# A change to a kernel

A Trainium2 kernel in Tile for eight cores. Each change is traced through the code before it is run; then its result is given, and at the end why.

## The inputs

From the reference program:

~~~python
D_MODEL = 1024
BATCH = 1
SEQ = 2048
DEPTH = 1
CHUNK = 64
Q_BLOCK = 128
EPS = 1e-6
D_MIX = D_MODEL
M_HEADS = 4
M_WIDTH = D_MIX // 2
M_HEAD_DIM = M_WIDTH // M_HEADS
CONV_WIDTH = 4
A_HEADS = 4
A_WIDTH = D_MIX - M_WIDTH
A_HEAD_DIM = A_WIDTH // A_HEADS
A_QK_DIM = A_HEAD_DIM // 2
IN_SIZES = (2 * M_WIDTH, M_WIDTH, M_WIDTH, M_HEADS, M_HEADS, A_WIDTH, A_WIDTH, A_WIDTH)
IN_COLS = sum(IN_SIZES)
IN_SPLITS = tuple(int(s) for s in np.cumsum(IN_SIZES)[:-1])
N_GROUPS = 4
EXPERTS_PER_GROUP = 8
N_EXPERTS = N_GROUPS * EXPERTS_PER_GROUP
TOP_K = 2
D_EXPERT = D_MODEL // 2
MOE_BLOCK = 256
kernel_name = 'hymba_mlstm_diffattn_hmoe_block'
_drawn_inputs = setup_float32
def setup_float32(seed: int = 0) -> dict:
    key = jax.random.key(0)
    ks = jax.random.split(key, 24)
    nrm = jax.random.normal
    f32 = jnp.float32
    L = DEPTH
    gain = lambda k, n: 1.0 + 0.01 * nrm(k, (L, n), f32)
    return {
        'x': nrm(ks[0], (BATCH, SEQ, D_MODEL), f32),
        'norm1_w': gain(ks[1], D_MODEL),
        'w_in': nrm(ks[2], (L, D_MODEL, IN_COLS), f32) * D_MODEL ** -0.5,
        'b_igate': 0.1 * nrm(ks[3], (L, M_HEADS), f32),
        'b_fgate': jnp.linspace(3.0, 6.0, M_HEADS, dtype=f32)[None, :] + 0.1 * nrm(ks[4], (L, M_HEADS), f32),
        'conv_w': nrm(ks[5], (L, CONV_WIDTH, 2 * M_WIDTH), f32) * CONV_WIDTH ** -0.5,
        'conv_b': 0.01 * nrm(ks[6], (L, 2 * M_WIDTH), f32),
        'm_norm_w': gain(ks[7], M_HEAD_DIM),
        'q_norm_w': gain(ks[8], A_QK_DIM),
        'k_norm_w': gain(ks[9], A_QK_DIM),
        'lambda_q1': 0.1 * nrm(ks[10], (L, A_QK_DIM), f32),
        'lambda_k1': 0.1 * nrm(ks[11], (L, A_QK_DIM), f32),
        'lambda_q2': 0.1 * nrm(ks[12], (L, A_QK_DIM), f32),
        'lambda_k2': 0.1 * nrm(ks[13], (L, A_QK_DIM), f32),
        'a_norm_w': gain(ks[14], A_HEAD_DIM),
        'w_out': nrm(ks[15], (L, D_MIX, D_MODEL), f32) * D_MIX ** -0.5,
        'norm2_w': gain(ks[16], D_MODEL),
        'w_group': nrm(ks[17], (L, D_MODEL, N_GROUPS), f32) * D_MODEL ** -0.5,
        'b_group': 0.01 * nrm(ks[18], (L, N_GROUPS), f32),
        'w_expert': nrm(ks[19], (L, D_MODEL, N_EXPERTS), f32) * D_MODEL ** -0.5,
        'b_expert': 0.01 * nrm(ks[20], (L, N_EXPERTS), f32),
        'w_gate': nrm(ks[21], (L, N_EXPERTS, D_MODEL, D_EXPERT), f32) * D_MODEL ** -0.5,
        'w_up': nrm(ks[22], (L, N_EXPERTS, D_MODEL, D_EXPERT), f32) * D_MODEL ** -0.5,
        'w_down': nrm(ks[23], (L, N_EXPERTS, D_EXPERT, D_MODEL), f32) * D_EXPERT ** -0.5,
    }
def setup_float32(seed=0):
    import zlib
    import numpy as np
    out = dict(_drawn_inputs(seed))
    spreads = {}
    factors = {'b_igate': 64.0,
     'conv_b': 4.506,
     'm_norm_w': 3.869,
     'q_norm_w': 5.106,
     'k_norm_w': 4.231,
     'lambda_q1': 5.857,
     'a_norm_w': 4.498,
     'norm2_w': 3.208,
     'b_group': 5.835,
     'b_expert': 4.807}
    for name, (base, spread) in spreads.items():
        noise = np.random.default_rng([zlib.crc32(name.encode()), seed]).standard_normal(out[name].shape)
        drawn = base * np.exp(spread * noise) if base else spread * noise
        out[name] = __import__('jax').numpy.asarray(drawn.astype(out[name].dtype))
    for name, factor in factors.items():
        out[name] = (out[name] * factor).astype(out[name].dtype)
    return out
def setup_inputs():
    return {k: jnp.asarray(v).astype(jnp.bfloat16) for k, v in setup_float32(0).items()}
~~~

## The kernel

This version passes the check below. Parts that the changes do not touch are left out, as marked.

~~~python
import math
from contextlib import ExitStack
import concourse.bass as bass
from concourse import mybir
A = mybir.AluOpType
AF = mybir.ActivationFunctionType
AX = mybir.AxisListType
F32 = mybir.dt.float32
BF = mybir.dt.bfloat16
F16 = mybir.dt.float16
I32 = mybir.dt.int32
U32 = mybir.dt.uint32
GROUPS = [list(range(8))]
# ... lines 14 to 19 left out
def kernel(tc, ins, outs):
    nc = tc.nc
    V, S, G, T = nc.vector, nc.scalar, nc.gpsimd, nc.tensor
# ... lines 23 to 30 left out
    xall = [nc.dram_tensor(f"xall{a}", [1024, 1024], BF, kind="Internal") for a in range(2)]
    pc = [nc.dram_tensor(f"pc{a}", [1024, 1024], BF, kind="Internal") for a in range(2)]
    es = ExitStack()
    with es:
        per = es.enter_context(tc.sbuf_pool(name="per", bufs=1))
        ps = es.enter_context(tc.psum_pool(name="ps", bufs=2))
        sm = es.enter_context(tc.sbuf_pool(name="sm", bufs=2))
        def pst(tag, shape, dt=F32):
            return ps.tile(shape, dt, name="ps_" + tag, tag=tag)
# ... lines 40 to 44 left out
        identh = per.tile([128, 128], F16, name="identh")
# ... lines 46 to 57 left out
        mrow = per.tile([1, 2, 128], F16, name="mrow")
# ... lines 59 to 74 left out
        pB = esB.enter_context(tc.sbuf_pool(name="pB", bufs=1, side="right"))
        esP = ExitStack()
        pP = esP.enter_context(tc.sbuf_pool(name="pP", bufs=1))
        pb2 = esP.enter_context(tc.sbuf_pool(name="pb2", bufs=2))
# ... lines 79 to 87 left out
        vr = per.tile([28, 128], BF, name="vr")
        dma(out=vr[0:8, :], in_=ins["norm1_w"][0].rearrange("(k p) -> k p", p=128))
        wv = ins["w_in"][0].rearrange("(k p) n -> p k n", p=128)
        wA = pP.tile([128, 8, 386], BF, name="wA")
        wG = pP.tile([128, 8, 8], BF, name="wG")
        wB = pP.tile([128, 8, 256], BF, name="wB")
        dma(out=wA[:, :, 0:64], in_=wv[:, :, bass.ds(pid * 64 + 2056, 64)])
        dma(out=wA[:, :, 64:128], in_=wv[:, :, bass.ds(pid * 64 + 2568, 64)])
        dma(out=wG[:], in_=wv[:, :, 2048:2056])
        dma(out=wA[:, :, 130:258], in_=wv[:, :, bass.ds(head * 128 + 3080, 128)])
        dma(out=wA[:, :, 258:322], in_=wv[:, :, bass.ds(pid * 64 + 1024, 64)])
        dma(out=wA[:, :, 322:386], in_=wv[:, :, bass.ds(pid * 64 + 1536, 64)])
# ... lines 100 to 103 left out
        bqk = pP.tile([128, 2, 64], BF, name="bqk")
# ... lines 105 to 115 left out
        bgt = per.tile([128, 2, 4], BF, name="bgt")
        dma(out=bgt[:, 0, :], in_=ins["b_igate"][0].partition_broadcast(128))
        dma(out=bgt[:, 1, :], in_=ins["b_fgate"][0].partition_broadcast(128))
        lamv = pP.tile([128, 4, 64], BF, name="lamv")
        for k, nme in enumerate(["lambda_q1", "lambda_k1", "lambda_q2", "lambda_k2"]):
            dma(out=lamv[:, k, :], in_=ins[nme][0].partition_broadcast(128))
        brb = per.tile([128, 36], BF, name="brb")
        dma(out=brb[:, 0:4], in_=ins["b_group"][0].partition_broadcast(128))
        dma(out=brb[:, 4:36], in_=ins["b_expert"][0].partition_broadcast(128))
        w2b = per.tile([128, 1024], BF, name="w2b")
        dma(out=w2b[:], in_=ins["norm2_w"][0].partition_broadcast(128))
        wrb = per.tile([128, 8, 36], BF, name="wrb")
        dma(out=wrb[:, :, 0:4], in_=ins["w_group"][0].rearrange("(k p) n -> p k n", p=128))
        dma(out=wrb[:, :, 4:36], in_=ins["w_expert"][0].rearrange("(k p) n -> p k n", p=128))
        xo = per.tile([128, 2, 1024], BF, name="xo")
# ... lines 131 to 133 left out
        def load_expert(pool, g, which="gu"):
            for nme, key, dct in (("g", "w_gate", eg), ("u", "w_up", eu)):
                if nme in which:
                    t = pool.tile([128, 8, 512], BF, name=f"e{nme}{g}")
                    dma(out=t[:], in_=ins[key][0][bass.ds(pid + 8 * g, 1)].rearrange("e (k p) f -> p (e k) f", p=128))
                    dct[g] = t
        def load_down(pool, g):
            td = pool.tile([128, 4, 1024], BF, name=f"ed{g}")
            dma(out=td[:], in_=ins["w_down"][0][bass.ds(pid + 8 * g, 1)].rearrange("e (k p) f -> p (e k) f", p=128))
            ed[g] = td
        x1 = [per.tile([128, 1024], F32, name=f"x1{a}") for a in range(2)]
        zt = x1[0][:, 0:512].bitcast(BF)
        V.memset(x1[0][:, 0:512], 0.0)
        vc = per.tile([128, 28], F32, name="vc")
        pv = pst("tp", [128, 28], BF)
        T.transpose(pv[:, 0:8], vr[0:8, :], identb[0:8, 0:8])
        V.tensor_copy(vc[:, 0:8], pv[:, 0:8])
        w1s = per.tile([128, 8], F32, name="w1s")
        V.tensor_scalar(out=w1s[:], in0=vc[:, 0:8], scalar1=32.0, scalar2=None, op0=A.mult)
        cw = per.tile([128, 10], F32, name="cw")
        wan = per.tile([128, 1], F32, name="wan")
        wqk = pP.tile([128, 64], F32, name="wqk")
        lp = pP.tile([128, 2, 64], F32, name="lp")
        lsum = per.tile([128, 2], F32, name="lsum")
        lexp = per.tile([128, 2], F32, name="lexp")
        neglam = per.tile([128, 1], F32, name="neglam")
        gb = per.tile([128, 2], F32, name="gb")
        brt = per.tile([128, 36], F32, name="brt")
        wr = per.tile([128, 8, 36], F32, name="wr")
        def small_vectors():
            pv = pst("tp", [128, 28], BF)
# ... lines 165 to 171 left out
            V.tensor_reduce(out=lsum[:], in_=lp[:], axis=AX.X, op=A.add)
            S.activation(out=lexp[:], in_=lsum[:], func=AF.Exp)
            V.scalar_tensor_tensor(out=neglam[:], in0=lexp[:, 1:2], scalar=-(0.8 - 0.6), in1=lexp[:, 0:1], op0=A.add, op1=A.subtract)
            V.tensor_copy(gb[:].unsqueeze(2), bgt[:, :, bass.ds(head, 1)])
            V.tensor_copy(brt[:], brb[:])
            for kt in range(8):
                G.tensor_scalar(out=wr[:, kt, :], in0=wrb[:, kt, :], scalar1=vc[:, 8 + kt:9 + kt], scalar2=None, op0=A.mult)
        oh8 = pP.tile([8, 4, 128], F16, name="oh8")
        oh8s = pP.tile([8, 4], F32, name="oh8s")
        V.tensor_reduce(out=oh8s[:], in_=identf[0:8, 0:8].rearrange("p (j h) -> p j h", h=2), axis=AX.X, op=A.add)
        V.tensor_copy(oh8[:], oh8s[:].unsqueeze(2).to_broadcast([8, 4, 128]))
        ss = pB.tile([128, 16], F32, name="ss")
        rs = pB.tile([128, 16], F32, name="rs")
        vx = pB.tile([128, 16, 129], F16, name="vx")
        mm = pB.tile([128, 16, 2, 65], F16, name="mm")
        gt = pB.tile([128, 16, 2], F32, name="gt")
        pre = [pP.tile([128, 3 + 2048], F16, name=f"pre{s}") for s in range(2)]
        qkT = [pB.tile([128, 2048], F16, name=f"qkT{s}") for s in range(2)]
        xT, QK, KB, QB, SD, rbs, qks, t4s = [], [], [], [], [], {}, {}, {}
        whi = pP.tile([128, 8, 386], F16, name="whi")
        wlo = pP.tile([128, 8, 130], F16, name="wlo")
        wB16 = pP.tile([128, 8, 256], F16, name="wB16")
        def stage_x(g):
            xTg = pb2.tile([128, 8, 512], BF, name="xT", tag="xT")
            xT.append(xTg)
            for j in range(4):
                i = 4 * g + j
                pt = pst("tp", [128, 8, 128], BF)
                for kt in range(8):
                    T.transpose(pt[:, kt, :], xts[i][:, kt * 128:(kt + 1) * 128], identb[:])
                (V.tensor_copy if j % 2 == 0 else S.copy)(xTg[:, :, j * 128:(j + 1) * 128], pt[:])
                junk = pb2.tile([128, 1024], BF, name="junk", tag="junk")
                S.activation(out=junk[:], in_=xts[i][:], func=AF.Square, accum_out=ss[:, i:i + 1])
            t4 = pb2.tile([128, 4], F32, name="t4", tag="t4", bufs=3)
# ... lines 206 to 208 left out
            rhl = pb2.tile([128, 4, 2], F16, name="rhl", tag="rhl")
# ... lines 210 to 212 left out
        def stage_proj(g):
            xTg = xT[g]
            qk = pb2.tile([128, 4, 130], F32, name="qk", tag="qk")
            qks[g] = qk
            for j in range(4):
                i = 4 * g + j
                pa = pst("mm", [128, 386])
                for kt in range(8):
                    lx = xTg[:, kt, j * 128:(j + 1) * 128]
                    if kt > 0:
                        T.matmul(pa[:, 0:130], lhsT=lx, rhs=wlo[:, kt, :], start=False, stop=False, skip_group_check=True)
                    T.matmul(pa[:], lhsT=lx, rhs=whi[:, kt, :], start=(kt == 0), stop=(kt == 7), skip_group_check=True)
                    if kt == 0:
                        T.matmul(pa[:, 0:130], lhsT=lx, rhs=wlo[:, kt, :], start=False, stop=False, skip_group_check=True)
                S.copy(qk[:, j, :], pa[:, 0:130])
                V.tensor_scalar(out=vx[:, i, 0:128], in0=pa[:, 130:258], scalar1=rs[:, i:i + 1], scalar2=None, op0=A.mult)
                V.tensor_scalar(out=mm[:, i, :, 0:64], in0=pa[:, 258:386].rearrange("p (a f) -> p a f", a=2), scalar1=rs[:, i:i + 1], scalar2=None, op0=A.mult)
            V.tensor_tensor(out=gt[:, 4 * g:4 * g + 4, :], in0=qk[:, :, 128:130], in1=rs[:, 4 * g:4 * g + 4].unsqueeze(2).to_broadcast([128, 4, 2]), op=A.mult)
        def stage_qk(g):
            qk = qks[g]
            qv = qk[:, :, 0:128].rearrange("p j (c f) -> p j c f", c=2)
            sq = pb2.tile([128, 4, 2, 64], F32, name="sq", tag="sq", bufs=1)
            S.activation(out=sq[:], in_=qv, func=AF.Square)
            s8 = pb2.tile([128, 8], F32, name="s8", tag="s8")
            V.tensor_reduce(out=s8[:], in_=sq[:].rearrange("p j c f -> p (j c) f"), axis=AX.X, op=A.add)
            e4 = pb2.tile([128, 4], F32, name="e4", tag="e4")
            V.tensor_scalar(out=e4[:], in0=t4s[g][:], scalar1=64 * EPS, scalar2=None, op0=A.mult)
            V.tensor_tensor(out=s8[:].rearrange("p (j c) -> p j c", c=2), in0=s8[:].rearrange("p (j c) -> p j c", c=2), in1=e4[:].unsqueeze(2).to_broadcast([128, 4, 2]), op=A.add)
            rn = pb2.tile([128, 8], F32, name="rn", tag="rn")
            G.tensor_tensor(out=rn[:], in0=s8[:], in1=mhalf[:, 0:8], op=A.pow)
            rnv = rn[:].rearrange("p (j c) -> p j c", c=2)
            qn = pb2.tile([128, 4, 2, 64], F32, name="qn", tag="qn")
            V.tensor_tensor(out=qn[:], in0=qv, in1=rnv.unsqueeze(3).to_broadcast([128, 4, 2, 64]), op=A.mult)
            qw = pb2.tile([128, 4, 64], F32, name="qw", tag="qw")
            G.tensor_tensor(out=qw[:], in0=qn[:, :, 0, :], in1=wqk[:].unsqueeze(1).to_broadcast([128, 4, 64]), op=A.mult)
            SA = pb2.tile([128, 4, 2, 64], F16, name="SA", tag="SA")
            SB = pb2.tile([128, 4, 2, 64], F16, name="SB", tag="SB")
            SC = pb2.tile([128, 4, 65], F16, name="SC", tag="SC")
            SDg = pB.tile([128, 4, 65], F16, name=f"SD{g}")
            SD.append(SDg)
            S.activation(out=SB[:], in_=qn[:, :, 1, :].unsqueeze(2).to_broadcast([128, 4, 2, 64]), func=AF.Copy, scale=8.0)
            S.activation(out=SA[:, :, 0, :], in_=qw[:], func=AF.Copy, scale=8.0)
# ... lines 255 to 258 left out
            QKg = pB.tile([128, 2, 512], F16, name=f"QK{g}")
            KBg = pB.tile([65, 512], F16, name=f"KB{g}")
            QK.append(QKg); KB.append(KBg)
            pt = pst("tp", [128, 2, 512], F16)
            for j in range(4):
                T.transpose(pt[:, 1, j * 128:(j + 1) * 128], SB[:, j].rearrange("p c f -> p (c f)"), identh[:])
            for j in range(4):
                T.transpose(pt[:, 0, j * 128:(j + 1) * 128], SA[:, j].rearrange("p c f -> p (c f)"), identh[:])
            V.tensor_copy(QKg[:], pt[:])
            pt = pst("tp", [128, 512], F16)
            for j in range(4):
                T.transpose(pt[0:65, j * 128:(j + 1) * 128], SC[:, j, :], identh[:])
            V.tensor_copy(KBg[:], pt[0:65, :])
        def stage_mqk(g):
            rhl = rbs[g]
            prT = pst("tp", [8, 128], F16)
            T.transpose(prT[:], rhl[:].rearrange("p j h -> p (j h)"), identh[:])
            rrow = pb2.tile([8, 128], F16, name="rrow", tag="rrow")
            V.tensor_copy(rrow[:], prT[:])
            prb = pst("mm", [128, 4, 128])
            for j in range(4):
                T.matmul(prb[:, j, :], lhsT=oh8[:, j, :], rhs=rrow[:], start=True, stop=True)
            rb = pb2.tile([128, 512], F32, name="rb", tag="rb")
            S.copy(rb[:], prb[:].rearrange("p a b -> p (a b)"))
            for s in range(2):
                pb = pst("s", [128, 512])
                for kt in range(8):
                    T.matmul(pb[:], lhsT=wB16[:, kt, s * 128:(s + 1) * 128], rhs=xT[g][:, kt, :], start=(kt == 0), stop=(kt == 7))
                pr = pre[s]
                o = 512 * g
                V.tensor_tensor(out=pr[:, 3 + o:3 + o + 512], in0=pb[:], in1=rb[:], op=A.mult)
                y = pb2.tile([128, 512], F32, name="y", tag="y")
                S.activation(out=y[:], in_=pr[:, o:o + 512], func=AF.Identity, scale=cw[:, 4 * s:4 * s + 1], bias=cw[:, 8 + s:9 + s])
                for tp in range(1, 4):
                    V.scalar_tensor_tensor(out=y[:], in0=pr[:, o + tp:o + tp + 512], scalar=cw[:, 4 * s + tp:4 * s + tp + 1], in1=y[:], op0=A.mult, op1=A.add)
# ... lines 294 to 304 stand in the diff
        G.memset(vx[:, :, 128:129], 1.0)
        G.memset(mm[:, :, 0, 64:65], 1.0)
        for s_ in range(2):
            G.memset(pre[s_][:, 0:3], 0.0)
        stage_x(1)
        stage_proj(0)
        small_vectors()
        stage_mqk(0)
        stage_qk(0)
        stage_x(2)
        stage_proj(1)
        stage_mqk(1)
# ... lines 317 to 325 stand in the diff
        pW = es.enter_context(tc.sbuf_pool(name="pW", bufs=1, reuse_waits="tile"))
        pb2 = esB.enter_context(tc.sbuf_pool(name="pa2", bufs=2, side="right", reuse_waits="tile"))
        load_expert(pW, 0)
        load_down(pW, 0)
# ... lines 330 to 334 left out
                dma(out=pc[a][k * 128:(k + 1) * 128, :], in_=zt)
        pM = es.enter_context(tc.sbuf_pool(name="pM", bufs=1))
        pd2 = es.enter_context(tc.sbuf_pool(name="pd2", bufs=2))
        esC = ExitStack()
# ... lines 339 to 344 stand in the diff
        fab = pB.tile([128, 16], F32, name="fab")
        V.scalar_tensor_tensor(out=fab[:], in0=gif[:, 1, :], scalar=-1.0, in1=gif[:, 1, :], op0=A.mult, op1=A.min)
        fe = pB.tile([128, 16], F32, name="fe")
        S.activation(out=fe[:], in_=fab[:], func=AF.Exp)
        fl = pB.tile([128, 16], F32, name="fl")
        S.activation(out=fl[:], in_=fe[:], func=AF.Ln, bias=1.0)
        V.scalar_tensor_tensor(out=gif[:, 1, :], in0=gif[:, 1, :], scalar=0.0, in1=fl[:], op0=A.min, op1=A.subtract)
        pg = pst("tp", [16, 2, 128])
        for k in range(2):
            T.transpose(pg[:, k, :], gif[:, k, :], identf[:])
        gr = pB.tile([16, 2, 128], F32, name="gr")
        V.tensor_copy(gr[:], pg[:])
        R3 = pB.tile([16, 3, 128], F32, name="R3")
        bi = pB.tile([16, 128], F32, name="bi")
        V.tensor_tensor_scan(out=bi[:], data0=gr[:, 1, :], data1=zer16[0:16, :], initial=0.0, op0=A.add, op1=A.add)
        po1 = pst("tp", [16, 1])
        T.matmul(po1[:], lhsT=us[0:16, 0:16], rhs=bi[:, 127:128], start=True, stop=True)
        off = pB.tile([16, 1], F32, name="off")
        V.tensor_copy(off[:], po1[:])
        V.tensor_scalar(out=R3[:, 2, :], in0=bi[:], scalar1=off[:], scalar2=None, op0=A.add)
        V.tensor_tensor(out=R3[:, 0, :], in0=gr[:, 0, :], in1=R3[:, 2, :], op=A.subtract)
        cm = pB.tile([16, 128], F32, name="cm")
        V.tensor_tensor_scan(out=cm[:], data0=R3[:, 0, :], data1=R3[:, 0, :], initial=0.0, op0=A.max, op1=A.max)
        po2 = pst("tp", [1, 16])
        T.matmul(po2[:], lhsT=cm[:, 127:128], rhs=identf[0:16, 0:16], start=True, stop=True)
        mrw = pB.tile([1, 17], F32, name="mrw")
        V.memset(mrw[:, 0:1], 0.0)
        trow = pB.tile([1, 16], F32, name="trow")
        V.tensor_copy(trow[:], po2[:])
        V.tensor_tensor_scan(out=mrw[:, 1:17], data0=trow[:], data1=trow[:], initial=0.0, op0=A.max, op1=A.max)
        po3 = pst("tp", [16, 1])
        T.matmul(po3[:], lhsT=mrw[:, 0:16], rhs=onesf[0:1, 0:1], start=True, stop=True)
        mpc = pB.tile([16, 1], F32, name="mpc")
        V.tensor_copy(mpc[:], po3[:])
        V.tensor_scalar(out=R3[:, 1, :], in0=cm[:], scalar1=mpc[:], scalar2=None, op0=A.max)
        nml = pB.tile([16, 2, 128], F16, name="nml")
        V.tensor_scalar(out=nml[:, 0, :], in0=R3[:, 1, :], scalar1=-1.0, scalar2=None, op0=A.mult)
        V.scalar_tensor_tensor(out=nml[:, 1, :], in0=R3[:, 1, :], scalar=-1.0, in1=nml[:, 0, :], op0=A.mult, op1=A.subtract)
        pbc = pst("tp", [128, 17])
        T.matmul(pbc[:], lhsT=onesf[0:1, :], rhs=mrw[:], start=True, stop=True)
        mbc = pB.tile([128, 17], F32, name="mbc")
        V.tensor_copy(mbc[:], pbc[:])
        pt3 = pst("tp", [128, 3, 16])
        for k in range(3):
            T.transpose(pt3[:, k, :], R3[:, k, :], identf[0:16, 0:16])
        tok = pB.tile([128, 3, 16], F32, name="tok")
        V.tensor_copy(tok[:], pt3[:])
        LSC = -0.5 * math.log(128.0)
        ab = pB.tile([128, 16], F32, name="ab")
        V.tensor_scalar(out=ab[:], in0=tok[:, 0, :], scalar1=LSC, scalar2=None, op0=A.add)
        ge = pB.tile([128, 4, 16], F32, name="ge")
        V.tensor_tensor(out=ge[:, 0, :], in0=tok[:, 0, :], in1=mbc[:, 1:17], op=A.subtract)
        V.scalar_tensor_tensor(out=ge[:, 1, :], in0=mbc[:, 0:16], scalar=LSC, in1=tok[:, 1, :], op0=A.add, op1=A.subtract)
        V.tensor_tensor(out=ge[:, 2, :], in0=mbc[:, 0:16], in1=mbc[:, 1:17], op=A.subtract)
        V.scalar_tensor_tensor(out=ge[:, 3, :], in0=tok[:, 2, :], scalar=-1.0, in1=tok[:, 1, :], op0=A.mult, op1=A.subtract)
        V.tensor_scalar(out=ge[:, 3, :], in0=ge[:, 3, :], scalar1=85.0, scalar2=None, op0=A.min)
# ... lines 401 to 408 stand in the diff
            for j in range(4):
                i = 4 * g + j
                T.transpose(pk[:, j, :], qkT[1][:, i * 128:(i + 1) * 128], identh[:])
            ktok = pb2.tile([128, 4, 128], F16, name="ktok", tag="ktok")
            S.copy(ktok[:], pk[:])
            wvt = pb2.tile([128, 4, 65], F16, name="wvt", tag="wvt")
            V.tensor_tensor(out=wvt[:], in0=mm[:, 4 * g:4 * g + 4, 0, :], in1=gx[:, 0, 4 * g:4 * g + 4].unsqueeze(2).to_broadcast([128, 4, 65]), op=A.mult)
            pu = pst("mm", [128, 4, 65])
            for j in range(4):
                T.matmul(pu[:, j, :], lhsT=ktok[:, j, :], rhs=wvt[:, j, :], start=True, stop=True)
            for j in range(4):
                i = 4 * g + j
                C = pb2.tile([128, 65], F32, name="C", tag="C")
# ... lines 422 to 425 left out
                Ch = pb2.tile([128, 65], F16, name="Ch", tag="Ch", bufs=6)
                S.copy(Ch[:], C[:])
                Chs.append((Ch, C))
            pd = pst("s", [128, 4, 128])
            T.matmul(pd[:].rearrange("p a b -> p (a b)"), lhsT=identb[:], rhs=cmask[:].rearrange("p a b -> p (a b)"), start=True, stop=False, skip_group_check=True)
            for j in range(4):
                for k in range(2):
                    T.matmul(pd[:, j, :], lhsT=oh16[:, 4 * g + j, :], rhs=nml[:, k, :], start=False, stop=(k == 1), skip_group_check=True)
            D = pb2.tile([128, 4, 128], F32, name="D", tag="D", bufs=1)
            for j in range(4):
                S.activation(out=D[:, j, :], in_=pd[:, j, :], func=AF.Exp, bias=ab[:, 4 * g + j:4 * g + j + 1])
            pS = pst("s", [128, 4, 128])
            for j in range(4):
                i = 4 * g + j
                T.matmul(pS[:, j, :], lhsT=qkT[1][:, i * 128:(i + 1) * 128], rhs=qkT[0][:, i * 128:(i + 1) * 128], start=True, stop=True)
            Pm = pb2.tile([128, 4, 128], F16, name="Pm", tag="Pm")
            V.tensor_tensor(out=Pm[:], in0=pS[:], in1=D[:], op=A.mult)
            pn = pst("mm", [128, 4, 65])
            for j in range(4):
                T.matmul(pn[:, j, :], lhsT=Pm[:, j, :], rhs=mm[:, 4 * g + j, 0, :], start=True, stop=True)
            nt = pb2.tile([128, 4, 65], F32, name="nt", tag="nt", bufs=1)
            pi = pst("s", [128, 4, 65])
# ... lines 448 to 453 left out
            ni = pb2.tile([128, 4, 65], F32, name="ni", tag="ni", bufs=1)
            n = 4 - j0
            V.tensor_tensor(out=ni[:, j0:4, :], in0=pi[:, j0:4, :], in1=gx[:, 1, 4 * g + j0:4 * g + 4].unsqueeze(2).to_broadcast([128, n, 65]), op=A.mult)
            V.tensor_tensor(out=nt[:, j0:4, :], in0=pn[:, j0:4, :], in1=ni[:, j0:4, :], op=A.add)
            dn = pb2.tile([128, 4], F32, name="dn", tag="dn")
# ... lines 459 to 461 left out
            rc = pb2.tile([128, 4], F32, name="rc", tag="rc")
            V.reciprocal(rc[:], dn[:])
            tg_ = pb2.tile([128, 4, 64], F32, name="tg", tag="tg", bufs=1)
            S.activation(out=tg_[:], in_=mm[:, 4 * g:4 * g + 4, 1, 0:64], func=AF.Tanh, scale=0.5)
            hh = pb2.tile([128, 4, 64], F32, name="hh", tag="hh", bufs=1)
# ... lines 467 to 514 stand in the diff
        def exchange_in(a):
# ... lines 516 to 522 stand in the diff
            sqa = pC.tile([128, 2, 512], F32, name="sqa", tag="c4", bufs=1)
            S.activation(out=sqa[:, 1].rearrange("p (h f) -> p h f", h=4), in_=of[:], func=AF.Square)
            S.activation(out=sqa[:, 0].rearrange("p (h c f) -> p h c f", h=4, c=2), in_=rv[:, :, :, 128:192], func=AF.Square)
            s8 = pC.tile([128, 8], F32, name="s8c", tag="s8")
            V.tensor_reduce(out=s8[:], in_=sqa[:].rearrange("p a (h f) -> p (a h) f", h=4), axis=AX.X, op=A.add)
            rn = pC.tile([128, 8], F32, name="rnc", tag="rn")
            rsqrt_into(rn[:], s8[:], 1.0 / 128, EPS, 8)
            hc = pC.tile([128, 1024], F16, name="hc", tag="hc", bufs=1)
            V.tensor_tensor(out=hc[:, 0:512].rearrange("p (h c f) -> p h c f", h=4, c=2), in0=rv[:, :, :, 128:192],
# ... lines 532 to 537 stand in the diff
            hT = pC.tile([128, 8, 128], F16, name="hT", tag="hT", bufs=1)
            S.activation(out=hT[:, 0:4, :], in_=pt[:, 0:4, :], func=AF.Copy, scale=vc[:, 26:27])
            V.tensor_scalar(out=hT[:, 4:8, :], in0=pt[:, 4:8, :], scalar1=wan[:], scalar2=None, op0=A.mult)
            for n in range(2):
                px = pst("mm", [128, 512])
                for kt in range(8):
                    T.matmul(px[:], lhsT=hT[:, kt, :], rhs=wo[:, kt, n * 512:(n + 1) * 512], start=(kt == 0), stop=(kt == 7))
                V.tensor_tensor(out=x1[a][:, n * 512:(n + 1) * 512], in0=px[:], in1=xo[:, a, n * 512:(n + 1) * 512], op=A.add)
            s2 = pC.tile([128, 1], F32, name="s2", tag="s2")
            junk = pC.tile([128, 1024], F16, name="junk2", tag="hc", bufs=1)
            S.activation(out=junk[:], in_=x1[a][:], func=AF.Square, accum_out=s2[:])
# ... lines 549 to 554 stand in the diff
                for k in range(4):
                    kt = hf * 4 + k
                    T.transpose(pt[:, k, :], x1[a][:, kt * 128:(kt + 1) * 128], identf[:])
                S.copy(x1T[:, hf * 4:hf * 4 + 4, :], pt[:])
            pl = pst("mm", [128, 36])
            for kt in range(8):
                T.matmul(pl[:], lhsT=x1T[:, kt, :], rhs=wr[:, kt, :], start=(kt == 0), stop=(kt == 7))
            lg = pC.tile([128, 36], F32, name="lg", tag="lg")
            V.scalar_tensor_tensor(out=lg[:], in0=pl[:], scalar=r2[:], in1=brt[:], op0=A.mult, op1=A.add)
# ... lines 564 to 570 left out
            V.tensor_copy(rt[a][:, 0:1], i8[:, 0:1])
# ... lines 572 to 575 left out
            S.activation(out=ee[:], in_=lg[:, 0:4], func=AF.Exp, bias=nm[:], accum_out=sg[:])
            ohg = pC.tile([128, 4], F32, name="ohg", tag="ohg")
            V.tensor_scalar(out=ohg[:], in0=iota8[:, 0:4], scalar1=rt[a][:, 0:1], scalar2=None, op0=A.is_equal)
            el = pC.tile([128, 4, 8], F32, name="el", tag="el")
            V.tensor_tensor(out=el[:], in0=lg[:, 4:36].rearrange("p (g e) -> p g e", g=4), in1=ohg[:].unsqueeze(2).to_broadcast([128, 4, 8]), op=A.mult)
            e8 = pC.tile([128, 8], F32, name="e8", tag="e8")
            V.tensor_reduce(out=e8[:], in_=el[:].rearrange("p g e -> p e g"), axis=AX.X, op=A.add)
# ... lines 583 to 586 left out
            V.tensor_copy(rt[a][:, 1:3], j8[:, 0:2])
            dd = pC.tile([128, 1], F32, name="dd", tag="dd")
            V.tensor_tensor(out=dd[:], in0=t8[:, 1:2], in1=t8[:, 0:1], op=A.subtract)
            S.activation(out=dd[:], in_=dd[:], func=AF.Exp)
            dv = pC.tile([128, 1], F32, name="dv", tag="dv")
            V.scalar_tensor_tensor(out=dv[:], in0=dd[:], scalar=1.0, in1=sg[:], op0=A.add, op1=A.mult)
# ... lines 593 to 605 stand in the diff
        G.iota(val[:, :, :, 0], pattern=[[0, 2], [128, 8]], base=0, channel_multiplier=1, allow_small_or_imprecise_dtypes=True)
        G.memset(val[:, :, :, 3:4], 1.0)
        io7 = pM.tile([128, 4, 7], F32, name="io7")
        G.iota(io7[:], pattern=[[0, 4], [128, 7]], base=128, channel_multiplier=0, allow_small_or_imprecise_dtypes=True)
        def finish_slots(a, psl, nb, pool, sfx=""):
            sv = pool.tile([128, nb, 4], F32, name=f"sv{a}_{nb}{sfx}", tag=f"sv{a}_{nb}{sfx}", bufs=1)
            V.tensor_copy(sv[:], psl[:])
            idx = pool.tile([128, nb], I32, name=f"idx{a}_{nb}{sfx}", tag=f"idx{a}_{nb}{sfx}", bufs=1)
            V.tensor_copy(idx[:], sv[:, :, 0])
            sif = pool.tile([128, nb], F32, name=f"sif{a}_{nb}{sfx}", tag=f"sif{a}_{nb}{sfx}", bufs=1)
            V.tensor_scalar(out=sif[:], in0=sv[:, :, 3], scalar1=-4096.0, scalar2=4096.0, op0=A.mult, op1=A.add)
            sidx = pool.tile([128, nb], I32, name=f"sidx{a}_{nb}{sfx}", tag=f"sidx{a}_{nb}{sfx}", bufs=1)
            V.tensor_tensor(out=sidx[:], in0=sif[:], in1=sv[:, :, 0], op=A.add)
            wsl = pool.tile([128, nb], F32, name=f"wsl{a}_{nb}{sfx}", tag=f"wsl{a}_{nb}{sfx}", bufs=1)
# ... lines 620 to 622 left out
        def dispatch(a):
            mt = lambda name, shape, dt=F32: pM.tile(shape, dt, name=name, tag=name, bufs=1)
            ra = rall[:, a]
# ... lines 626 to 635 left out
            pcu = pst("mm", [128, 2, 32])
# ... lines 637 to 644 left out
            inc_ = mt("inc", [128, 4, 8])
# ... lines 646 to 656 left out
            V.tensor_reduce(out=sl[:], in_=sl4[:].rearrange("p g t -> p t g"), axis=AX.X, op=A.add)
            V.tensor_scalar(out=sl[:], in0=sl[:], scalar1=-1.0, scalar2=None, op0=A.add)
            psl = pst("mm", [128, 4, 4])
            for t in range(8):
                oh = pd2.tile([128, 4 * CAP], F16, name="oh", tag="oh", bufs=2)
                V.tensor_scalar(out=oh[:], in0=iot[:], scalar1=sl[:, t:t + 1], scalar2=None, op0=A.is_equal)
                for sb in range(4):
                    T.matmul(psl[:, sb, :], lhsT=oh[:, sb * 128:(sb + 1) * 128], rhs=va[:, t, :], start=(t == 0 and sb == 0), stop=(t == 7), skip_group_check=True)
            slots = finish_slots(a, psl, 4, pM)
            xg = []
            for g in range(4):
                t = pd2.tile([128, 1024], BF, name="xg", tag="xg", bufs=4)
                G.indirect_dma_start(out=t[:], out_offset=None, in_=xall[a][:, :], in_offset=bass.IndirectOffsetOnAxis(ap=slots[0][:, g:g + 1], axis=0))
                xg.append(t)
            ex = mt(f"ex{a}", [128, 4, 7])
            V.tensor_tensor(out=ex[:], in0=inc_[:, :, 7:8].to_broadcast([128, 4, 7]), in1=io7[:], op=A.is_gt)
            nbx = mt(f"nbx{a}", [128, 4])
            V.tensor_reduce(out=nbx[:], in_=ex[:], axis=AX.X, op=A.add)
# ... lines 675 to 684 left out
            V.tensor_tensor(out=ov[:], in0=pos[:], in1=cbs[:].unsqueeze(2).to_broadcast([128, 4, 8]), op=A.add)
            V.tensor_tensor(out=ov[:], in0=ov[:], in1=ox[:], op=A.mult)
            osl = mt(f"osl{a}", [128, 8])
            V.tensor_reduce(out=osl[:], in_=ov[:].rearrange("p g t -> p t g"), axis=AX.X, op=A.add)
            V.tensor_scalar(out=osl[:], in0=osl[:], scalar1=-1.0, scalar2=None, op0=A.add)
            disp[a] = (slots, xg, nxi, cb, osl)
        def ffn_block(a, xg, wg, wu, wd, sidx, wsl):
            xgT = pd2.tile([128, 8, CAP], BF, name="xgT", tag="xgT")
            pt = pst("tp", [128, 8, 128], BF)
            for kt in range(8):
                T.transpose(pt[:, kt, :], xg[:, kt * 128:(kt + 1) * 128], identb[:])
            V.tensor_copy(xgT[:], pt[:])
            hid = pd2.tile([128, 4, CAP], BF, name="hid", tag="hid")
            pg_ = pst("mm", [128, 4, CAP])
            pu_ = pst("s", [128, 4, CAP])
            for f in range(4):
                for kt in range(8):
                    T.matmul(pg_[:, f, :], lhsT=wg[:, kt, f * 128:(f + 1) * 128], rhs=xgT[:, kt, :], start=(kt == 0), stop=(kt == 7))
                for kt in range(8):
                    T.matmul(pu_[:, f, :], lhsT=wu[:, kt, f * 128:(f + 1) * 128], rhs=xgT[:, kt, :], start=(kt == 0), stop=(kt == 7))
                if f % 2 == 1:
                    fs = slice(f - 1, f + 1)
                    sl_ = pd2.tile([128, 2, CAP], F32, name="sl_", tag="sl_")
                    S.activation(out=sl_[:], in_=pg_[:, fs, :], func=AF.Silu)
                    V.tensor_tensor(out=hid[:, fs, :], in0=pu_[:, fs, :], in1=sl_[:], op=A.mult)
            y = pd2.tile([128, 1024], BF, name="yo", tag="yo")
            for n in range(2):
                py = pst("o", [128, 512])
# ... lines 713 to 716 left out
                else:
                    S.activation(out=y[:, 512:1024], in_=py[:], func=AF.Copy, scale=wsl)
            G.indirect_dma_start(out=pc[a][:, :], out_offset=bass.IndirectOffsetOnAxis(ap=sidx, axis=0), in_=y[:], in_offset=None, bounds_check=1023, oob_is_err=False)
        def ffn(a, g):
            (idx, sidx, wsl), xg = disp[a][0], disp[a][1]
            ffn_block(a, xg[g], eg[g], eu[g], ed[g], sidx[:, g:g + 1], wsl[:, g:g + 1])
        def overflow_slots(a, sls, sfx=""):
            psl = pst("mm", [128, 1, 4])
            for t in range(8):
                oh = pd2.tile([128, 4 * CAP], F16, name="oh", tag="oh", bufs=2)
                V.tensor_scalar(out=oh[:, 0:128], in0=iot[:, 0:128], scalar1=sls[:, t:t + 1], scalar2=None, op0=A.is_equal)
                T.matmul(psl[:, 0, :], lhsT=oh[:, 0:128], rhs=val[:, a, t, :], start=(t == 0), stop=(t == 7))
            slots = finish_slots(a, psl, 1, pM, sfx)
            xg = pd2.tile([128, 1024], BF, name="xg5" + sfx, tag="xg" if sfx else "xg5", bufs=4 if sfx else 1)
            G.indirect_dma_start(out=xg[:], out_offset=None, in_=xall[a][:, :], in_offset=bass.IndirectOffsetOnAxis(ap=slots[0][:, 0:1], axis=0))
            return slots, xg
        def block_group(a, ctr):
            gq = pM.tile([128, 4], F32, name="gq", tag="gq", bufs=1)
            if ctr is None:
                V.tensor_scalar(out=gq[:], in0=disp[a][3][:, 1:5], scalar1=0.0, scalar2=None, op0=A.is_le)
            else:
                V.tensor_scalar(out=gq[:], in0=disp[a][3][:, 1:5], scalar1=128.0, scalar2=ctr, op0=A.mult, op1=A.is_le)
            gf = pM.tile([128, 1], F32, name="gf", tag="gf", bufs=1)
            V.tensor_reduce(out=gf[:], in_=gq[:], axis=AX.X, op=A.add)
            return gf
        def overflow_prep(a):
            _, _, nxi, cb, osl = disp[a]
            slots, xg = overflow_slots(a, osl)
# ... lines 745 to 751 left out
            return slots, xg, si
        def overflow(a, prep):
            _, _, nxi, cb, osl = disp[a]
            (idx, sidx, wsl), xg, si = prep
            sel = nc.values_load(si[0:1, 0:1], min_val=0, max_val=5)
            for arm in tc.Switch(sel, 6):
                if arm == 0:
                    continue
                if arm < 5:
                    g = arm - 1
                    ffn_block(a, xg, eg[g], eu[g], ed[g], sidx[:, 0:1], wsl[:, 0:1])
# ... lines 763 to 766 left out
                with tc.For_i(0, n, 1):
# ... lines 768 to 772 left out
                    (_, sidx2, wsl2), xg2 = overflow_slots(a, sls, "L")
# ... lines 774 to 777 left out
        def ret_in(a):
            rp = [pR.tile([128, 8, 512], BF, name=f"rp{a}{n}", tag=f"rp{n}") for n in range(2)]
            src = pc[a][:, :].rearrange("(s p) d -> p s d", s=8)
            with tc.collective(replica_groups=GROUPS, shared_outs=[rp[0][:], rp[1][:]], sems=2) as cc:
                incs = [cc.remote_dma_broadcast_einops(rp[n][:], src[:, :, n * 512:(n + 1) * 512], remote_sem=cc.sems[n], rearrange="R p S d -> S p R d") for n in range(2)]
                for n in range(2):
                    cc.wait_inc(cc.sems[n], incs[n], acquire=[rp[n][:]])
            return rp
        def ret_out(a, rp):
            fo = [pR.tile([128, 512], BF, name=f"fo{a}{n}", tag=f"fo{n}") for n in range(2)]
            ev = [pR.tile([128, 8, 512], BF, name=f"ev{a}{n}", tag=f"ev{n}") for n in range(2)]
            for n in range(2):
                pf = pst("o", [128, 512])
                for r in range(8):
                    T.matmul(pf[:], lhsT=identb[:], rhs=rp[n][:, r, :], start=(r == 0), stop=(r == 7))
                V.tensor_tensor(out=fo[n][:], in0=pf[:], in1=x1[a][:, n * 512:(n + 1) * 512], op=A.add)
            with tc.collective(replica_groups=GROUPS, shared_outs=[ev[0][:], ev[1][:]], sems=2, stream="ret") as cc:
                incs = [cc.remote_dma_broadcast_einops(ev[n][:], fo[n][:], remote_sem=cc.sems[n], repeat="R p d -> S p R d") for n in range(2)]
                for n in range(2):
# ... lines 797 to 819 stand in the diff
        load_expert(pD, 2, "u")
        load_down(pD, 2)
# ... lines 822 to 845 stand in the diff
        ret_out(1, rp)
~~~

## The check

Each version is built for the chip and then run in the instruction-level simulator with its race detector on. The run must end, and the outputs must be finite and agree with the reference within bounds. A version can fail by a data race, a semaphore race, a deadlock, NaN or inf, wrong values, a read of memory that it has not written, or a refusal by the build. The simulator fills memory that was never written with NaN and refuses most reads of bytes that still belong to an earlier tile. Tile gives a tile its slot at its first write; tiles of one tag take their slots in the order in which the code first writes them, while other ready work may be reordered; a deadlock over slots is found when the kernel is built. The race detector takes semaphore waits and drains, with what follows from them, as order. Queue order serves between TensorE's matmuls and transposes, except in the row-tile case below; on another engine it does not order a compute instruction's write after an earlier compute instruction's read, whatever the distance. It also counts as data races, when nothing orders them, two engines on one PSUM bank and 32-partition quadrant, reads included; two matmuls from different row tiles of one tiling mode into one bank and quadrant; and two Pool instructions in which different Q7 cores both read or both write the same 16 partitions, the cores being counted from each operand's start partition. A wait on an engine's compute instruction covers its earlier compute instructions. Most reads of SBUF or PSUM bytes last written under another tensor's name are refused, padding included.

## Change 1, to the kernel above

~~~diff
--- before.py
+++ after.py
@@ -294,11 +294,60 @@
                 th = pb2.tile([128, 512], F32, name="th", tag="th")
                 S.activation(out=th[:], in_=y[:], func=AF.Tanh)
                 V.scalar_tensor_tensor(out=qkT[s][:, o:o + 512], in0=th[:], scalar=1.0, in1=y[:], op0=A.add, op1=A.mult)
+        snd = [per.tile([128, 8, 192], F16, name=f"snd{a}") for a in range(2)]
+        rcv = [per.tile([128, 8, 192], F16, name="rcv")] * 2
+        QBs = {}
+        def attn_max(g, tag="mm"):
+            nmx = pB.tile([128, 4, 4], F32, name="nmx", tag="nmx", bufs=2)
+            for j in range(4):
+                nch = g + 1
+                for c in range(nch):
+                    w = 512 if c < g else (j + 1) * 128
+                    pS = pst(tag, [128, 512])
+                    if c == g:
+                        T.matmul(pS[:, w - 128:w], lhsT=mrow[:, 0, :], rhs=mrow[:, 1, :], start=True, stop=False, skip_group_check=True)
+                    T.matmul(pS[:, 0:w], lhsT=QK[g][0:64, 0, j * 128:(j + 1) * 128], rhs=QK[c][0:64, 1, 0:w], start=(c < g), stop=True, skip_group_check=True)
+                    V.tensor_reduce(out=nmx[:, j, c:c + 1], in_=pS[:, 0:w], axis=AX.X, op=A.max, negate=True)
+            V.tensor_reduce(out=SD[g][:, :, 64:65], in_=nmx[:, :, 0:g + 1], axis=AX.X, op=A.min)
+            pt = pst("tp", [128, 512], F16)
+            for j in range(4):
+                T.transpose(pt[0:65, j * 128:(j + 1) * 128], SD[g][:, j, :], identh[:])
+            QBg = pB.tile([65, 512], F16, name="QB", tag="QB", bufs=3)
+            V.tensor_copy(QBg[:], pt[0:65, :])
+            QBs[g] = QBg
+        pos_ = {}
+        def attn(g, lo=0, hi=99):
+            QBg = QBs[g]
+            if lo == 0:
+                pos_[g] = [pst("o", [128, 2, 129]) for _ in range(2)]
+            po = pos_[g]
+            nk = 4 * g + 4
+            for kt in range(lo, min(nk, hi)):
+                kg, kj = divmod(kt, 4)
+                q0 = kj * 128 if kg == g else 0
+                w = 512 - q0
+                pS = pst("s", [128, 512])
+                T.matmul(pS[:, 0:w], lhsT=QK[kg][:, 1, kj * 128:(kj + 1) * 128], rhs=QK[g][:, 0, q0:512], start=True, stop=False)
+                T.matmul(pS[:, 0:w], lhsT=KB[kg][:, kj * 128:(kj + 1) * 128], rhs=QBg[:, q0:512], start=False, stop=True)
+                pT = pB.tile([128, 512], F16, name="pT", tag="pT", bufs=3)
+                S.activation(out=pT[:, 0:w], in_=pS[:, 0:w], func=AF.Exp)
+                if kg == g:
+                    V.memset(pT[64:128, 0:64], 0.0)
+                for j in range(q0 // 128, 4):
+                    T.matmul(po[j // 2][:, j % 2, :], lhsT=pT[:, j * 128 - q0:(j + 1) * 128 - q0], rhs=vx[:, kt, :],
+                             start=(kt == 0 and j % 2 == 0), stop=(kt == 4 * g + j), skip_group_check=True)
+            if hi < nk:
+                return
+            rl = pB.tile([128, 4], F32, name="rl", tag="rl", bufs=2)
+            for b in range(2):
+                V.reciprocal(rl[:, 2 * b:2 * b + 2], po[b][:, :, 128])
+                a, t0 = divmod(4 * g + 2 * b, 8)
+                V.tensor_tensor(out=snd[a][:, t0:t0 + 2, 0:128], in0=po[b][:, :, 0:128], in1=rl[:, 2 * b:2 * b + 2].unsqueeze(2).to_broadcast([128, 2, 128]), op=A.mult)
         stage_x(0)
         V.tensor_copy(wA[:, :, 128:129], wG[:, :, bass.ds(head, 1)])
         V.tensor_copy(wA[:, :, 129:130], wG[:, :, bass.ds(head + 4, 1)])
         for kt in range(8):
-            S.activation(out=whi[:, kt, :], in_=wA[:, kt, :], func=AF.Copy, scale=w1s[:, kt:kt + 1])
+            V.tensor_scalar(out=whi[:, kt, :], in0=wA[:, kt, :], scalar1=w1s[:, kt:kt + 1], scalar2=None, op0=A.mult)
             V.scalar_tensor_tensor(out=wlo[:, kt, :], in0=wA[:, kt, 0:130], scalar=w1s[:, kt:kt + 1], in1=whi[:, kt, 0:130], op0=A.mult, op1=A.subtract)
         for kt in range(8):
             G.tensor_scalar(out=wB16[:, kt, :], in0=wB[:, kt, :], scalar1=w1s[:, kt:kt + 1], scalar2=None, op0=A.mult)
@@ -317,9 +366,11 @@
         stage_qk(1)
         stage_x(3)
         stage_proj(2)
+        attn_max(0, "o")
         stage_mqk(2)
         stage_qk(2)
         stage_proj(3)
+        attn_max(1, "o")
         stage_mqk(3)
         stage_qk(3)
         esP.close()
@@ -339,6 +390,8 @@
         pC = esC.enter_context(tc.sbuf_pool(name="pC", bufs=2))
         wo = pC.tile([128, 8, 1024], BF, name="wo", bufs=1)
         dma(out=wo[:], in_=ins["w_out"][0].rearrange("(k p) n -> p k n", p=128))
+        attn_max(2)
+        attn(0)
         gif = pB.tile([128, 2, 16], F32, name="gif")
         for k in range(2):
             V.tensor_scalar(out=gif[:, k, :], in0=gt[:, :, k], scalar1=gb[:, k:k + 1], scalar2=None, op0=A.add)
@@ -401,8 +454,6 @@
         gx = pB.tile([128, 4, 16], F32, name="gx")
         S.activation(out=gx[:], in_=ge[:], func=AF.Exp)
         dump("gx", gx[:], [128, 4, 16]); dump("tok", tok[:], [128, 3, 16])
-        snd = [per.tile([128, 8, 192], F16, name=f"snd{a}") for a in range(2)]
-        rcv = [per.tile([128, 8, 192], F16, name=f"rcv{a}") for a in range(2)]
         Chs = []
         def mlstm(g):
             pk = pst("tp", [128, 4, 128], F16)
@@ -467,48 +518,10 @@
             V.tensor_tensor(out=hh[:], in0=nt[:, :, 0:64], in1=rc[:].unsqueeze(2).to_broadcast([128, 4, 64]), op=A.mult)
             a, b = divmod(4 * g, 8)
             V.scalar_tensor_tensor(out=snd[a][:, b:b + 4, 128:192], in0=tg_[:], scalar=1.0, in1=hh[:], op0=A.add, op1=A.mult)
-        QBs = {}
-        def attn_max(g):
-            nmx = pb2.tile([128, 4, 4], F32, name="nmx", tag="nmx")
-            for j in range(4):
-                nch = g + 1
-                for c in range(nch):
-                    w = 512 if c < g else (j + 1) * 128
-                    pS = pst("mm", [128, 512])
-                    if c == g:
-                        T.matmul(pS[:, w - 128:w], lhsT=mrow[:, 0, :], rhs=mrow[:, 1, :], start=True, stop=False, skip_group_check=True)
-                    T.matmul(pS[:, 0:w], lhsT=QK[g][0:64, 0, j * 128:(j + 1) * 128], rhs=QK[c][0:64, 1, 0:w], start=(c < g), stop=True, skip_group_check=True)
-                    V.tensor_reduce(out=nmx[:, j, c:c + 1], in_=pS[:, 0:w], axis=AX.X, op=A.max, negate=True)
-            V.tensor_reduce(out=SD[g][:, :, 64:65], in_=nmx[:, :, 0:g + 1], axis=AX.X, op=A.min)
-            pt = pst("tp", [128, 512], F16)
-            for j in range(4):
-                T.transpose(pt[0:65, j * 128:(j + 1) * 128], SD[g][:, j, :], identh[:])
-            QBg = pb2.tile([65, 512], F16, name="QB", tag="QB")
-            V.tensor_copy(QBg[:], pt[0:65, :])
-            QBs[g] = QBg
-        def attn(g):
-            QBg = QBs[g]
-            po = [pst("o", [128, 2, 129]) for _ in range(2)]
-            nk = 4 * g + 4
-            for kt in range(nk):
-                kg, kj = divmod(kt, 4)
-                q0 = kj * 128 if kg == g else 0
-                w = 512 - q0
-                pS = pst("s", [128, 512])
-                T.matmul(pS[:, 0:w], lhsT=QK[kg][:, 1, kj * 128:(kj + 1) * 128], rhs=QK[g][:, 0, q0:512], start=True, stop=False)
-                T.matmul(pS[:, 0:w], lhsT=KB[kg][:, kj * 128:(kj + 1) * 128], rhs=QBg[:, q0:512], start=False, stop=True)
-                pT = pb2.tile([128, 512], F16, name="pT", tag="pT", bufs=3)
-                S.activation(out=pT[:, 0:w], in_=pS[:, 0:w], func=AF.Exp)
-                if kg == g:
-                    V.memset(pT[64:128, 0:64], 0.0)
-                for j in range(q0 // 128, 4):
-                    T.matmul(po[j // 2][:, j % 2, :], lhsT=pT[:, j * 128 - q0:(j + 1) * 128 - q0], rhs=vx[:, kt, :],
-                             start=(kt == 0 and j % 2 == 0), stop=(kt == 4 * g + j), skip_group_check=True)
-            rl = pb2.tile([128, 4], F32, name="rl", tag="rl")
-            for b in range(2):
-                V.reciprocal(rl[:, 2 * b:2 * b + 2], po[b][:, :, 128])
-                a, t0 = divmod(4 * g + 2 * b, 8)
-                V.tensor_tensor(out=snd[a][:, t0:t0 + 2, 0:128], in0=po[b][:, :, 0:128], in1=rl[:, 2 * b:2 * b + 2].unsqueeze(2).to_broadcast([128, 2, 128]), op=A.mult)
+        mlstm(0)
+        attn_max(3)
+        attn(1)
+        mlstm(1)
         h2 = [per.tile([128, 1024], BF, name=f"h2{a}") for a in range(2)]
         rt = [per.tile([128, 8], F32, name=f"rt{a}") for a in range(2)]
         rall = per.tile([128, 2, 8, 8], F32, name="rall")
@@ -516,7 +529,8 @@
             with tc.collective(replica_groups=GROUPS, shared_outs=[rcv[a][:]], sems=1) as cc:
                 inc = cc.remote_dma_broadcast_einops(rcv[a][:], snd[a][:], remote_sem=cc.sems[0], rearrange="R p S f -> S p R f")
                 cc.wait_inc(cc.sems[0], inc, acquire=[rcv[a][:]])
-        def phase_c(a):
+        cst = {}
+        def c1(a):
             rv = rcv[a][:].rearrange("p (h c) f -> p h c f", c=2)
             of = pC.tile([128, 4, 128], F32, name="of", tag="of", bufs=1)
             V.scalar_tensor_tensor(out=of[:], in0=rv[:, :, 1, 0:128], scalar=neglam[:], in1=rv[:, :, 0, 0:128], op0=A.mult, op1=A.add)
@@ -532,6 +546,9 @@
                             in1=rn[:, 0:4].unsqueeze(2).unsqueeze(3).to_broadcast([128, 4, 2, 64]), op=A.mult)
             V.tensor_tensor(out=hc[:, 512:1024].rearrange("p (h f) -> p h f", h=4), in0=of[:],
                             in1=rn[:, 4:8].unsqueeze(2).to_broadcast([128, 4, 128]), op=A.mult)
+            cst[a] = hc
+        def c2(a):
+            hc = cst[a]
             pt = pst("tp", [128, 8, 128], F16)
             for kt in range(8):
                 T.transpose(pt[:, kt, :], hc[:, kt * 128:(kt + 1) * 128], identh[:])
@@ -549,6 +566,9 @@
             r2 = pC.tile([128, 1], F32, name="r2", tag="r2")
             rsqrt_into(r2[:], s2[:], 1.0 / 1024, EPS, 1)
             V.scalar_tensor_tensor(out=h2[a][:], in0=x1[a][:], scalar=r2[:], in1=w2b[:], op0=A.mult, op1=A.mult)
+            cst[a] = r2
+        def c3(a):
+            r2 = cst[a]
             x1T = pC.tile([128, 8, 128], F32, name="x1T", tag="c4", bufs=1)
             for hf in range(2):
                 pt = pst("s", [128, 4, 128])
@@ -593,13 +613,15 @@
             V.reciprocal(rt[a][:, 3:4], dv[:])
             V.tensor_tensor(out=rt[a][:, 4:5], in0=rt[a][:, 3:4], in1=dd[:], op=A.mult)
             V.memset(rt[a][:, 5:8], 0.0)
-        def exchange_mid(a):
+        def exchange_h2(a):
             xo_v = xall[a][:, :].rearrange("(r p) d -> p r d", r=8)
-            with tc.collective(replica_groups=GROUPS, shared_outs=[xall[a][:, :], rall[:, a]], sems=2) as cc:
-                i2 = cc.remote_dma_broadcast_einops(rall[:, a], rt[a][:], remote_sem=cc.sems[1], repeat="R p e -> S p R e")
-                i1 = cc.remote_dma_broadcast_einops(xo_v, h2[a][:], remote_sem=cc.sems[0], repeat="R p d -> S p R d")
-                cc.wait_inc(cc.sems[1], i2, acquire=[rall[:, a]])
-                cc.wait_inc(cc.sems[0], i1, acquire=[xall[a][:, :]])
+            with tc.collective(replica_groups=GROUPS, shared_outs=[xall[a][:, :]], sems=1) as cc:
+                inc = cc.remote_dma_broadcast_einops(xo_v, h2[a][:], remote_sem=cc.sems[0], repeat="R p d -> S p R d")
+                cc.wait_inc(cc.sems[0], inc, acquire=[xall[a][:, :]])
+        def exchange_rt(a):
+            with tc.collective(replica_groups=GROUPS, shared_outs=[rall[:, a]], sems=1, stream="rt") as cc:
+                inc = cc.remote_dma_broadcast_einops(rall[:, a], rt[a][:], remote_sem=cc.sems[0], repeat="R p e -> S p R e")
+                cc.wait_inc(cc.sems[0], inc, acquire=[rall[:, a]])
         iot = pM.tile([128, 4 * CAP], F16, name="iot")
         G.iota(iot[:], pattern=[[1, 4 * CAP]], base=0, channel_multiplier=0, allow_small_or_imprecise_dtypes=True)
         val = pM.tile([128, 2, 8, 4], F16, name="val")
@@ -797,23 +819,19 @@
                     cc.wait_inc(cc.sems[n], incs[n], acquire=[ev[n][:]])
             for n in range(2):
                 dma(out=out[0, a * 1024:(a + 1) * 1024, n * 512:(n + 1) * 512].rearrange("(r p) d -> p r d", r=8), in_=ev[n][:])
-        attn_max(0)
-        attn_max(1)
-        attn(0)
-        mlstm(0)
-        attn_max(2)
-        attn(1)
-        mlstm(1)
         exchange_in(0)
-        attn_max(3)
         attn(2)
-        phase_c(0)
-        exchange_mid(0)
+        c1(0)
         mlstm(2)
+        c2(0)
+        exchange_h2(0)
         mlstm(3)
+        c3(0)
+        exchange_rt(0)
+        attn(3, 0, 9)
         dispatch(0)
         prep0 = overflow_prep(0)
-        attn(3)
+        attn(3, 9)
         exchange_in(1)
         esB.close()
         pD = es.enter_context(tc.sbuf_pool(name="pD", bufs=1, side="right", reuse_waits="tile"))
@@ -822,24 +840,27 @@
         load_expert(pD, 3)
         load_down(pD, 3)
         ffn(0, 0)
+        c1(1)
         ffn(0, 1)
-        phase_c(1)
-        exchange_mid(1)
+        c2(1)
+        exchange_h2(1)
+        ffn(0, 2)
+        c3(1)
+        exchange_rt(1)
+        ffn(0, 3)
         esC.close()
         for a in range(2):
             dump(f"rcv{a}", rcv[a][:], [128, 8, 192], F16)
             dump(f"x1{a}", x1[a][:], [128, 1024]); dump(f"rt{a}", rt[a][:], [128, 8])
-        ffn(0, 2)
-        ffn(0, 3)
         pR = es.enter_context(tc.sbuf_pool(name="pR", bufs=1, reuse_waits="tile"))
+        dispatch(1)
         overflow(0, prep0)
-        dispatch(1)
         prep1 = overflow_prep(1)
+        rp = ret_in(0)
         ffn(1, 0)
-        rp = ret_in(0)
         ffn(1, 1)
+        ret_out(0, rp)
         ffn(1, 2)
-        ret_out(0, rp)
         ffn(1, 3)
         overflow(1, prep1)
         rp = ret_in(1)
~~~

### Trace

**Step 1. The hunks.**
- Hunk 1 moves `snd`, `rcv`, `attn_max` and `attn` up. `rcv` becomes one tile listed twice. `nmx`, `QB` (now bufs=3), `pT` and `rl` go from `pb2` to `pB`. `attn_max` gains a PSUM tag, and `attn` gains `lo`/`hi` with `pos_`. `whi` is scaled on VectorE.
- Hunks 2 and 3 place `attn_max(0, "o")` and `attn_max(1, "o")` among the stages, and `attn_max(2)`, `attn(0)` before `gif`.
- Hunks 4 and 5 remove the old definitions and place `mlstm(0)`, `attn_max(3)`, `attn(1)`, `mlstm(1)`.
- Hunks 6 to 9 cut `phase_c` into `c1`, `c2`, `c3`, handing over through `cst`.
- Hunk 10 splits `exchange_mid` into `exchange_h2` and `exchange_rt` (stream "rt").
- Hunks 11 and 12 reorder the tail: `attn(3)` in two parts, `c1/c2/c3(1)` among the `ffn(0, g)` calls, `dispatch(1)` before `overflow(0, prep0)`, `ret_in(0)` before `ffn(1, 0)`.

**Step 2. `whi` on VectorE.** The operands are `wA` bf16 [128, 386] in SBUF, a float32 `[128, 1]` scalar `w1s` and an F16 output in SBUF. The Trainium skill's VectorE page allows a pointer scalar of its own dtype and says compute is fp32, so the product rounds once to F16. `wlo` then subtracts the same `whi`. Legal, with the same values.

**Step 3. Early `attn_max`.** Is everything written before it is read?
- `attn_max(0, "o")` reads `QK[0]` and `SD[0]`, appended by `stage_qk(0)`, several stages earlier. `attn_max(1, "o")` comes after `stage_qk(1)`. `attn_max(2)` and `attn_max(3)` come after every stage.
- Column 64 of `SD[g]` is written by the min reduce before the transposes. Who writes its columns 0:64 and `mrow` is left out; the relative order for those is unchanged.
- For g=1, j=0: c=0 has w=512 and start=True; c=1 has w=128, where the mask matmul starts the group and the next accumulates. Nothing differs from before but the bank tag.

**Step 4. QB slots.** There are three slots: QB0, QB1, QB2, then QB3 takes QB0's. QB0's last reader is `attn(0)`, placed before `attn_max(3)`. No cycle there. `nmx` has two slots and each is dead by the end of its own call. `pT` rotates over three, each freed by its own matmuls.

**Step 5. PSUM tag "o", two slots.** Both are held by `pos_[3]` from `attn(3, 0, 9)` until the end of `attn(3, 9)`. Between them stand `dispatch(0)` and `overflow_prep(0)`, whose printed tiles use "mm"; some of their lines are left out. The split runs kt 0 to 8, returns since 9 < 16, then resumes at 9 through 15 and ends by reading `po`. The start flag fires at kt=0, j even only, so the second part accumulates. `ffn(0, 0)`, which uses "o", follows. The earlier "o" tiles of `attn_max` are freed by their reduces. This holds on the printed lines.

**Step 6. One `rcv`.** `exchange_in(0)` writes it and `c1(0)` reads it three times: `of`, `sqa[:, 0]` and `hc[:, 0:512]`. No later part of half 0 reads it, as `c2` works from `hc`. `exchange_in(1)` comes after `c1(0)` in the code and names the tile in `shared_outs`. A collective has ready signals that its peers wait for, so each core's write-after-read dependency reaches the senders. `c1(1)` reads after `wait_inc(..., acquire=[rcv[a][:]])`.

**Step 7. Split c phases.** Tag "hc" (bufs=1) goes hc(0), junk(0), hc(1), junk(1). hc(0) is last read by the transposes of `c2(0)`, before junk is written. Tag "c4" goes sqa(0), x1T(0), sqa(1), x1T(1), also in turn. `r2` passes through `cst` and has two slots. `esC.close()` comes after `c3(1)`. These orders are consistent.

**Step 8. Split exchange.** `rt[a]` is complete at the end of `c3(a)`, `h2[a]` at the end of `c2(a)`. `dispatch(a)` comes after both. Each collective has one semaphore and its own wait. All cores run the same order.

**Step 9. `dispatch(1)` before `overflow(0, prep0)`: tag "xg", bufs=4.** First writes of that tag in code order:
- `dispatch(0)`: `tag="xg", bufs=4`, four tiles, filling slots 0 to 3, each freed by the transposes of `ffn(0, g)`.
- `dispatch(1)`: four more, taking slots 0 to 3 after `ffn(0, 0..3)`. They are read by `ffn(1, 0)` to `ffn(1, 3)`.
- `overflow(0, prep0)`: `overflow_slots(a, sls, "L")`, which allocates `tag="xg" if sfx else "xg5"` with `bufs=4 if sfx else 1`. The suffix is "L", so this is a ninth "xg" tile, written by its indirect DMA inside `tc.For_i`.

Can a slot be free for the ninth? It takes the place of a tile of `dispatch(1)`, whose only printed reader is `ffn(1, g)`. All four stand after `overflow(0, prep0)`. In the old order `overflow(0, prep0)` came before `dispatch(1)`, so the L tile found the slots of half 0 already released.

**Step 10. Could `ffn(1, 0)` be scheduled ahead of the loop?** Its first write is `pt`, tag "tp", by the transposes that read `xg`. The arms of the Switch call `ffn_block(a, xg, eg[g], ...)`, which also first-write "tp", "xgT", "hid" and "yo" earlier in the code. Tiles of one tag are first written in code order, so `ffn(1, 0)`'s pt waits for overflow(0)'s. A dynamic block is also scheduled as a unit. So the loop's xg2 waits for a release by `ffn(1, 0)`, and `ffn(1, 0)` waits for the overflow block. That is a closed cycle, and it does not depend on whether the loop runs any trip, because slots are given when the kernel is built.

**Step 11. Rest of the tail.** The "xg5" tile of `prep0` is freed by overflow(0) before `prep1`, so that tag is in order. Whether `nxi` and `cb` carry the half in their tag is on left-out lines. `ret_in(0)` follows `overflow(0)`, the last writer of `pc[0]`. `ret_out(0, rp)` uses "o" between ffns, freed at once. SBUF: `pB` gains about 6 KiB and `per` loses 3 KiB; the total cannot be formed.

**Step 12. Weighing.** Values, PSUM groups and exchanges hold on the printed lines. The tag "xg" needs a fifth live slot of four, on every schedule. The forecast is a slot deadlock found when the kernel is built.

Verdict before the run: it deadlocks (chance of passing: 5 in 100).

### Result

The version deadlocked.

~~~text
concourse.bass_interp.DeadlockException: Deadlock detected!
Tile xg5L_3663 (needed by I-3191, BassTileSwitchBlock from kernel.py::779) is waiting for a slot of tag 'xg' of pool 'pd2' (bufs=4); all of that tag's slots are held by xg_3142, xg_3146, xg_3150, xg_3154.
If the tiles on a line above must be live at the same time, raise bufs= for their tag or give some of them another tag.
Core 0, ins I-4085, InstTensorScalarPtr from kernel.py::749 deadlocked waiting for instruction I-3651, InstTensorScalarPtr from kernel.py::749 to start in instruction I-4085
Core 0, ins I-4086, InstMatmult from kernel.py::750 deadlocked waiting for instruction I-4085, InstTensorScalarPtr from kernel.py::749 to complete in instruction I-4086
Core 0, ins I-4086, InstMatmult from kernel.py::750 deadlocked waiting for instruction I-3696, InstMatmult from kernel.py::724 to start in instruction I-4086
Core 0, ins I-4086, InstMatmult from kernel.py::750 deadlocked waiting for instruction I-3206, InstMatmult from kernel.py::724 to start in instruction I-4086
Core 0, ins I-4086, InstMatmult from kernel.py::750 deadlocked waiting for instruction I-3506, InstMa
~~~

## Trying a fix

Steps 9 and 10 found it: xg5L_3663 is the "L" tile inside the Switch block, and xg_3142, xg_3146, xg_3150 and xg_3154 are the four of dispatch(1). Putting overflow(0, prep0) back before dispatch(1) needs no fifth slot; raising bufs would spend 2 KiB per partition.

~~~diff
--- before.py
+++ after.py
@@ -854,6 +854,6 @@
             dump(f"x1{a}", x1[a][:], [128, 1024]); dump(f"rt{a}", rt[a][:], [128, 8])
         pR = es.enter_context(tc.sbuf_pool(name="pR", bufs=1, reuse_waits="tile"))
+        overflow(0, prep0)
         dispatch(1)
-        overflow(0, prep0)
         prep1 = overflow_prep(1)
         rp = ret_in(0)
~~~

The L tile now finds slots that ffn(0, 0) to ffn(0, 3) released, and the four tiles of dispatch(1) follow it, read by ffn(1, g) after the block. The order of these two calls is that of the passing version, so no slot or byte is added. What remains are parts that the deadlock hid: the single rcv and the two split exchanges with the stream "rt", all of which hold on the printed lines. Chance of passing: 80 in 100.

The patched version passed the check.

The run confirms that putting `overflow(0, prep0)` back before `dispatch(1)` removes the deadlock, and that the rest of the change passes together; no part of it was tested alone, nor was the patched version run on a chip. The patch cures the fault. It gives up the early `dispatch(1)`, so the later half's dispatch no longer stands before the overflow block. Two other places to mend are a fifth slot for the tag "xg" and a tag of its own for the "L" tile, as the message proposes; whether they build also rests on the SBUF total.

## Why change 1 failed

Tiles of one tag are first written in code order, and slots are given when the kernel is built, so a block must find its slots without a release that itself waits for the block. Here the readers `ffn(1, g)` wait for the block through the tag "tp". The rule comes from the statement of the check. Before the change `overflow(0, prep0)` stood ahead of `dispatch(1)`, and the "L" tile took a slot that half 0 had already released.

On a chip. The build stops while the instructions are being ordered, so no program exists and nothing reaches a chip.

The trace in hindsight. The forecast was right, and by the true cause. Step 9 decided it, and step 10 closed the cycle; the message names the full tag but does not print the chain through "tp", so that link rests on the code. Step 1 numbers the hunks wrongly from hunk 6 on: the diff has eleven, of which 6 to 8 cut `phase_c`, 9 splits `exchange_mid`, and 10 and 11 reorder the tail. The changes it describes are right, and the forecast does not rest on the numbers. The pass of the patched version bears out steps 5 to 8 on the "o" tag, the single `rcv`, the split phases and the split exchanges. It leaves open step 11's doubt about the tags of `nxi` and `cb`.

To carry over. When a producer of a full tag's tiles is moved ahead of a block, check whether that block, its loops and arms included, takes a tile of the same tag while the moved tiles' readers still stand after the block and cannot be scheduled ahead of it.
